# A change to a kernel

A Trainium2 kernel in raw Bass. Each change is traced through the code before it is run; then its result is given, and at the end why.

## The inputs

From the reference program:

~~~python
D_MODEL = 1024
BATCH = 1
SEQ = 256
DEPTH = 2
CHUNK = 64
Q_BLOCK = 128
NORM_EPS = 1e-6
N_MIXERS = 2
N_GDN_LAYERS = (DEPTH + 1) // 2
N_MLA_LAYERS = DEPTH // 2
GDN_K_HEADS = D_MODEL // 128
GDN_V_HEADS = 2 * GDN_K_HEADS
GDN_HEAD_K = 128
GDN_HEAD_V = 128
GDN_CONV = 4
GDN_KEY_DIM = GDN_K_HEADS * GDN_HEAD_K
GDN_VAL_DIM = GDN_V_HEADS * GDN_HEAD_V
GDN_CONV_DIM = 2 * GDN_KEY_DIM + GDN_VAL_DIM
GDN_IN_DIM = GDN_CONV_DIM + GDN_VAL_DIM + 2 * GDN_V_HEADS
MLA_HEADS = D_MODEL // 128
MLA_Q_RANK = 3 * D_MODEL // 8
MLA_KV_RANK = D_MODEL // 4
MLA_NOPE = 128
MLA_ROPE = 64
MLA_V = 128
MLA_IN_DIM = MLA_Q_RANK + MLA_KV_RANK + MLA_ROPE
ROPE_BASE = 10000.0
D_FF = -(-8 * D_MODEL // (3 * 256)) * 256
HEAD_DIM = 64
ROPE_THETA = 10000.0
BLOCK = 128
NEG_INF = -1e30
DA_HEADS = D_MODEL // (2 * HEAD_DIM)
DA_QK = DA_HEADS * 2 * HEAD_DIM
DA_V = DA_HEADS * 2 * HEAD_DIM
WINDOW = 128
SW_HEADS = D_MODEL // HEAD_DIM
SW_KV_HEADS = 4
SW_GROUP = SW_HEADS // SW_KV_HEADS
def setup_inputs(seed=0):
    out = dict(first_inputs(seed))
    for name, value in second_inputs(seed + 1).items():
        if name != "x":
            out[name + "_2"] = value
    return out
def setup_inputs(seed=0):
    import zlib
    import numpy as np
    out = dict(_drawn_inputs(seed))
    spreads = {}
    factors = {'gdn_out_norm': 2.866,
     'mla_q_norm': 8.0,
     'mla_kv_norm': 6.503,
     'ffn_norm_2': 3.323,
     'da_q_norm_2': 5.159,
     'da_k_norm_2': 5.117,
     'da_subln_2': 3.762,
     'kv_norm_2': 8.0,
     'k_norm_2': 8.0,
     'sw_q_norm_2': 8.0,
     'sw_sinks_2': 24.132}
    for name, (base, spread) in spreads.items():
        noise = np.random.default_rng([zlib.crc32(name.encode()), seed]).standard_normal(out[name].shape)
        drawn = base * np.exp(spread * noise) if base else spread * noise
        out[name] = __import__('jax').numpy.asarray(drawn.astype(out[name].dtype))
    for name, factor in factors.items():
        out[name] = (out[name] * factor).astype(out[name].dtype)
    return out
~~~

## The kernel

This version passes the check below. Parts that the changes do not touch are left out, as marked.

~~~python
from contextlib import ExitStack
import math
import concourse.bass as bass
from concourse import mybir
F32 = mybir.dt.float32
F32R = mybir.dt.float32r
I32 = mybir.dt.int32
ALU = mybir.AluOpType
ACT = mybir.ActivationFunctionType
AX_X = mybir.AxisListType.X
P = 128
SEQ = 256
T = SEQ // P
D = 1024
KC = D // P
DFF = 2816
FT = DFF // P
HALF = 512
# ... lines 19 to 29 left out
LH, NOPE, ROPE = 8, 128, 64
QR, KVR = 384, 256
LAT = QR + KVR + ROPE
HD = 64
DA_HEADS, SW_HEADS, SW_KV = 8, 16, 4
# ... lines 35 to 60 left out
class Signals:
    def __init__(self, sem):
# ... lines 63 to 74 left out
        self.dve_step = sem("dve_step")
# ... lines 76 to 96 left out
        self.silu_done = sem("silu_done")
# ... lines 98 to 139 left out
        self.o_psum = sem("o_psum")
# ... lines 141 to 163 left out
class Projection:
    def __init__(self, first, nk):
        self.first, self.nk, self.pieces = first, nk, nk // 2
class FeedForward:
    def __init__(self, f, gu, down):
        self.f, self.gu, self.down = f, gu, down
class Transposes:
    def __init__(self, fills, banks, base, splits):
# ... lines 172 to 179 stand in the diff
        self.max = sem(f"{name}_max")
        self.exps = sem(f"{name}_exps")
        self.pT_psum = sem(f"{name}_pT_psum")
        self.pT = sem(f"{name}_pT")
        self.o_psum = sem(f"{name}_o_psum")
        self.end = sem(f"{name}_end")
class Chain:
    def __init__(self, eng, sem):
        self.eng, self.sem, self.n, self.turn = eng, sem, 0, 0
# ... lines 189 to 192 left out
    def wait(self):
        self.eng.wait_ge(self.sem, self.turn + self.n)
    def begin(self, i, per):
        self.start, self.per = self.n, per
        self.turn = i * per
    def end(self, times):
        assert self.n - self.start == self.per, (self.n - self.start, self.per)
        self.n = self.start + times * self.per
        self.turn = 0
# ... lines 202 to 208 left out
def program(nc, a, out):
    with ExitStack() as ctx:
# ... lines 211 to 215 left out
        B = [ctx.enter_context(nc.psum_tensor(f"bank{i}", [P, HALF], F32)) for i in range(8)]
# ... lines 217 to 221 left out
        with ExitStack() as under:
            arena = under.enter_context(nc.sbuf_tensor("arena", [P, 12288], F32))
        parts = sb("parts", 12288, F32R)
        work = sb("work", 11648)
# ... lines 226 to 229 left out
        small = sb("small", 1024)
# ... lines 231 to 236 left out
        def view(region, at, *shape):
            n = 1
            for d in shape:
                n *= d
            flat = region[:, at:at + n]
            names = "abcd"[:len(shape)]
            if len(shape) == 1:
                return flat
            return flat.rearrange(f"p ({' '.join(names)}) -> p {' '.join(names)}",
                                  **{c: d for c, d in zip(names[1:], shape[1:])})
        def const(name):
            at, cols = CONST[name]
            return consts[:, at:at + cols]
        ident, ones = const("ident"), const("ones")
# ... lines 251 to 254 left out
        def cell(cols):
            at = cells[0]
            cells[0] += cols
            assert cells[0] <= 1024
            return small[:, at:at + cols]
# ... lines 260 to 263 left out
        def add(items):
# ... lines 265 to 299 left out
        STATS = 9
# ... lines 301 to 327 left out
        g_vn, g_vd, g_s, g_r = (view(work, under_as + n * GH * GD, GH, GD) for n in range(4))
# ... lines 329 to 334 left out
        ba = cell(T * 2 * VH).rearrange("p (t n) -> p t n", t=T)
        beta = cell(T * VH).rearrange("p (t n) -> p t n", t=T)
        gl = cell(T * VH).rearrange("p (t n) -> p t n", t=T)
        gcum = cell(T * VH).rearrange("p (t n) -> p t n", t=T)
        ed0 = cell(VH)
        neg_eg1, eg1 = cell(VH), cell(VH)
        tmp32 = [cell(T * VH).rearrange("p (t n) -> p t n", t=T) for _ in range(3)]
        rqk = cell(T * 2 * KH).rearrange("p (t n) -> p t n", t=T)
        oss = cell(T * VH).rearrange("p (t n) -> p t n", t=T)
        l_cat = view(arena, 0, T, LAT)
        l_kr2 = view(arena, 1408, T, 2, ROPE)
        l_krT = view(arena, 1664, SEQ)
        l_qr = view(arena, 1920, T, LH, ROPE)
        l_qnT = view(arena, 2944, LH, SEQ)
        l_knT = view(arena, 4992, LH, SEQ)
# ... lines 350 to 366 stand in the diff
        w_q = view(arena, 0, T, D)
        w_k = view(arena, 4096, T, SW_KV, HD)
        w_v = view(arena, 4608, T, SW_KV * HD)
# ... lines 370 to 381 stand in the diff
        l_qraw = view(work, 10496, T, LH, ROPE)
        def level_mask(n):
            return const("level")[:, n * P:(n + 1) * P].unsqueeze(1).to_broadcast([P, T * GH, P])
# ... lines 385 to 399 left out
        def piece_slot(slots, n):
            k, cols, _ = pieces[n]
# ... lines 402 to 406 left out
        def split_high(act, n, i=0):
# ... lines 408 to 412 left out
            nc.scalar.activation(piece_slot(w_high, n), piece_slot(ring, n), ACT.Copy).then_inc(s.w_hi, 1)
# ... lines 414 to 430 left out
        def transposed(eng, call):
            end = call.base + len(call.fills) - 1
# ... lines 433 to 446 left out
        def empty_banks(eng, call, odd):
            for n, (_, outs) in enumerate(call.fills):
                g = call.base + n
                bank = B[call.banks[n % len(call.banks)]]
                if call.splits >= 0:
                    if odd:
                        eng.wait_ge(s.tp_psum, g + 1)
                        for dst, col, n_cols, by in outs:
                            last = nc.scalar.activation(dst[:, 0, :], bank[:, col:col + n_cols], ACT.Copy,
                                                        scale=1.0 if by is None else by)
# ... lines 457 to 468 left out
                for dst, col, n_cols, by in outs:
                    src = bank[:, col:col + n_cols]
# ... lines 471 to 475 left out
        def pair_fills(source, dst, tiles, by=None):
# ... lines 477 to 483 left out
        def norm_fills(k):
            name, row = NORM_GAINS[k]
            fills = []
            for b in range(KC // 2):
                ins = [(hn[:, t, (2 * b + q) * P:(2 * b + q + 1) * P], q * SEQ + t * P) for q in range(2) for t in range(T)]
                outs = [(hT[:, :, 2 * b + q, :], q * SEQ, SEQ, gain(name, row + 2 * b + q)) for q in range(2)]
                if k == 7:
                    outs += [(hT2[:, :, 2 * b + q, :], q * SEQ, SEQ, gain("kv_norm_2", 2 * b + q)) for q in range(2)]
# ... lines 492 to 498 left out
        tp_qr = add_transposes(pair_fills(lambda t, f: l_qr[:, t, 2 * f:2 * f + 2, :].rearrange("p h n -> p (h n)"), l_qrT, LH // 2), [6, 7])
# ... lines 500 to 502 left out
        tp_dq = add_transposes(pair_fills(lambda t, f: d_qkv[:, t, f * P:(f + 1) * P], d_qT, 8)
                               + pair_fills(lambda t, f: d_qkv[:, t, D + f * P:D + (f + 1) * P], d_kT, 8), [0, 1, 2, 3])
        tp_do = add_transposes(pair_fills(lambda t, f: at_o[:, t, f * P:(f + 1) * P], at_oT, 8, gain("da_subln_2", 0)), [0, 1, 2, 3])
        for k in (6, 7):
            tp_norm[k] = add_transposes(norm_fills(k), [0, 1, 2, 3])
        tp_sq = add_transposes(pair_fills(lambda t, f: w_q[:, t, f * P:(f + 1) * P], w_qT, 8)
# ... lines 509 to 517 stand in the diff
        @block.sync
        def _(sp):
            sp.dma_start(x, a["x"].rearrange("(t p) d -> p t d", p=P)).then_inc(s.x_loaded, 16)
            for n, (k, cols, src) in enumerate(pieces):
                if n >= RING:
                    sp.wait_ge(s.w_lo, n - RING + 1)
                sp.dma_start(piece_slot(ring, n).rearrange("p (k n) -> p k n", k=k), src).then_inc(w_ready[n % RING], 16)
            sp.wait_ge(s.x_ready, T * STATS)
# ... lines 526 to 528 left out
        def _(pe):
            mm = nc.tensor.matmul
            def norm(k):
                m = TURN[k]
                for t in range(T):
# ... lines 534 to 536 left out
                    for n, (ins, _) in enumerate(tp_norm[k].fills):
                        for src, col in ins[t::T]:
                            last = nc.tensor.transpose(B[n][:, col:col + P], src, ident)
# ... lines 540 to 557 left out
            def projection(pr, src, ready=None):
                for n in range(pr.pieces):
# ... lines 560 to 562 left out
                    for t in range(T):
                        for c in range(2):
                            k = 2 * n + c
                            for h in range(2):
                                last = mm3(B[4 + 2 * t + h][:, :], [src[:, b, k, t * P:(t + 1) * P] for b in range(2)],
                                           [w[b][:, c, h * HALF:(h + 1) * HALF] for b in range(2)], k == 0, k == pr.nk - 1)
# ... lines 569 to 571 left out
            def tile_pair(bank, n0, j, i):
                pe.wait_ge(s.w_lo, i * RING + (n0 + j + 1))
                w = [slots[(n0 + j) % SPLIT][:, :].rearrange("p (k n) -> p k n", k=KC) for slots in (w_high, w_low)]
                for q in range(2):
                    for k in range(KC):
                        last = mm3(bank[:, q * SEQ:(q + 1) * SEQ], [w[b][:, k, q * P:(q + 1) * P] for b in range(2)],
                                   [hT[:, b, k, :] for b in range(2)], k == 0, k == KC - 1)
                last.then_inc(s.piece_used, 1)
            def ffn(F):
                def gate_up(j, i):
                    pair = i * 2 + j // 2
                    if j % 2 == 0:
                        pe.wait_ge(s.ffn_act, pair + (F.f * GU + 1))
                    tile_pair(B[j % 4], F.gu, j, i)
# ... lines 586 to 617 stand in the diff
            nc.tensor.transpose(B[1][:, 0:P], work[:, P:2 * P], ident).then_inc(s.table_psum, 1)
            pe.wait_ge(s.table_ready, 2)
            norm(0)
            w = landed(pe, a_ba)
            for t in range(T):
                for k in range(KC):
                    last = mm3(B[4][:, t * 2 * VH:(t + 1) * 2 * VH], [hT[:, b, k, t * P:(t + 1) * P] for b in range(2)],
                               [w[b][:, k, :] for b in range(2)], k == 0, k == KC - 1)
# ... lines 626 to 632 left out
            mm(B[5][:, 0:T * VH], const("cum"), gl.rearrange("p t n -> p (t n)"), start=True, stop=True)
            mm(B[5][:, T * VH:T * VH + VH], ones, gl[:, 0, :], start=True, stop=True).then_inc(s.gcum_psum, 1)
# ... lines 635 to 730 left out
            for c in range(4):
# ... lines 732 to 738 left out
                for t in range(T):
                    for k in range(3):
                        last = mm3(B[4 + c % 2][:, (2 * (c // 2) + t) * P:(2 * (c // 2) + t + 1) * P], [l_cqT[:, b, k, t * P:(t + 1) * P] for b in range(2)],
                                   [w[b][:, k, :, NOPE:NOPE + ROPE] for b in range(2)], k == 0, k == 2)
# ... lines 743 to 757 left out
                last.then_inc(s.piece_used, 1)
            pe.wait_ge(s.qr_ready, 1)
            pe.wait_ge(s.kn_ready, 4)
            pe.wait_ge(s.v_ready, 4)
# ... lines 762 to 770 stand in the diff
            projection(a_lout, at_oT)
            norm(3)
            ffn(ffns[1])
            norm(5)
            for c in range(6):
                by_tokens(a_da + 2 * c, HALF, lambda t: B[(2 * c + t) % 8],
                          lambda t: c >= 4 and pe.wait_ge(s.da_copied, 2 * c + t - 7))
            pe.wait_ge(s.da_roped, 1)
# ... lines 779 to 787 stand in the diff
            projection(a_dout, at_oT)
            norm(6)
            ffn(ffns[2])
            norm(7)
            by_tokens(a_kv, HALF, lambda t: B[t], src=hT2)
            for c in range(2):
                by_tokens(a_swq + 2 * c, HALF, lambda t: B[2 + 2 * c + t])
            pe.wait_ge(s.sw_roped, 1)
# ... lines 796 to 804 stand in the diff
            projection(a_sout, at_oT)
            norm(8)
            ffn(ffns[3])
        @block.scalar
        def _(act):
            f = nc.scalar.activation
            own = Chain(act, s.act_step)
            def norm(k, pr=None):
                f(warm[:, k:k + 1], seed[:, 8:9], ACT.Sqrt)
                for t in range(T):
# ... lines 815 to 818 left out
                    f(hn[:, t, :], x[:, t, :], ACT.Square, accum_out=ssq[:, t:t + 1]).then_inc(s.sq_done, 1)
# ... lines 820 to 824 left out
                    cols = D if t == 0 else HALF
                    f(hn[:, t, 0:cols], x[:, t, 0:cols], ACT.Copy, scale=rstd[:, t:t + 1]).then_inc(s.hn_a, 1)
# ... lines 827 to 838 left out
                turns(act, 2 * GU, gate)
                projection(F.down)
            def projection(pr):
# ... lines 842 to 864 stand in the diff
            for n in range(SPLIT):
                split_high(act, n)
            act.dma_start(consts[:, P:N_CONST], a["consts"][:, P:N_CONST]).then_inc(s.consts_loaded, 16)
            act.dma_start(vectors[:, :], a["vectors"].partition_broadcast(P)).then_inc(s.small_loaded, 16)
            with nc.allow_non_contiguous_dma(reason="two small vectors of positions"):
# ... lines 870 to 876 stand in the diff
            for n, src in enumerate((turn_, ang)):
                for b in range(2):
                    last = f(rope[:, b, n, :, :], src[:, 2 * b:2 * b + 2, :], ACT.Sin)
# ... lines 880 to 883 left out
            own(f(tmp32[1], tmp32[1], ACT.Exp, scale=-1.0))
            f(tmp32[2], ba[:, :, 0:VH], ACT.Exp, scale=-1.0)
            f(alog, alog, ACT.Exp)
            own.wait()
            f(tmp32[1], tmp32[1], ACT.Ln, bias=ones[:, 0:1]).then_inc(s.ba_act, 1)
            def silu(j, i):
# ... lines 890 to 892 left out
                f(qkvT[:, ds(i * (2 * RING) + 2 * j, 2), :].rearrange("p q n -> p (q n)"),
                  cv[:, j, :, :].rearrange("p q n -> p (q n)"), ACT.Silu).then_inc(s.silu_done, 1)
            turns(act, 16, silu)
            act.wait_ge(s.gcum_ready, 1)
            f(ed0, ed0, ACT.Exp)
            f(eg1, gcum[:, 1, :], ACT.Exp).then_inc(s.eg_ready, 1)
            act.wait_ge(s.rqk_inv, 1)
            f(rqk, rqk, ACT.Sqrt).then_inc(s.rqk_sqrt, 1)
            with act.Fori(0, GROUPS) as g:
                act.wait_ge(s.g_end, g + 1)
                f(g_vs.rearrange("p q n -> p (q n)"), qkvT[:, ds(g * GH + 2 * KH, GH), :].rearrange("p q n -> p (q n)"),
                  ACT.Copy).then_inc(s.vs_staged, 1)
# ... lines 905 to 909 left out
                f(g_d.rearrange("p t h n -> p (t h n)"), g_d.rearrange("p t h n -> p (t h n)"), ACT.Exp).then_inc(s.dexp_ready, 1)
# ... lines 911 to 914 left out
                for lv in range(1, LEVELS):
                    for t in range(T):
                        act.wait_ge(s.p_psum, g * (2 * LEVELS - 2) + (2 * (lv - 1) + t + 1))
                        f(g_p[:, t, :, :].rearrange("p h n -> p (h n)"), B[2 + t][:, :], ACT.Copy).then_inc(s.p_ready, 1)
                act.wait_ge(s.s_psum, g + 1)
                f(g_s.rearrange("p h n -> p (h n)"), B[2][:, :], ACT.Copy).then_inc(s.s_ready, 1)
            act.wait_ge(s.g_end, GROUPS + 1)
            for n in range(8):
# ... lines 923 to 926 left out
                for t in range(T):
                    f(gd_z[:, t, (n // 2) * HALF:(n // 2 + 1) * HALF], B[4 + (n - 1 + t) % 4][:, :], ACT.Silu).then_inc(s.z_silu, 1)
# ... lines 929 to 968 left out
            for c in range(2):
                used(act, a_kvup + c)
                split_high(act, a_kvup + c + SPLIT)
                for n in range(2):
                    m = 2 * c + n
                    f(l_knT[:, 2 * m:2 * m + 2, :].rearrange("p h n -> p (h n)"), B[[6, 7, 0, 1][m]][:, :], ACT.Copy).then_inc(s.kn_ready, 1)
# ... lines 975 to 982 left out
            for n in range(12):
                used(act, a_da + n)
                split_high(act, a_da + n + SPLIT)
                if n % 2:
                    for t in range(T):
                        f(d_qkv[:, t, (n // 2) * HALF:(n // 2 + 1) * HALF], B[(n - 1 + t) % 8][:, :], ACT.Copy).then_inc(s.da_copied, 1)
# ... lines 989 to 991 left out
            f(lam[:, 0:2], lam[:, 0:2], ACT.Exp).then_inc(s.lam_ready, 1)
# ... lines 993 to 1001 left out
            for n in range(6):
# ... lines 1003 to 1006 left out
                for t in range(T):
                    if n == 1:
                        f(w_k[:, t, :, :].rearrange("p h n -> p (h n)"), B[t][:, 0:256], ACT.Copy)
                        f(w_v[:, t, :], B[t][:, 256:512], ACT.Copy).then_inc(s.sw_copied, 1)
                    else:
                        f(w_q[:, t, (n // 2 - 1) * HALF:(n // 2) * HALF], B[n - 1 + t][:, :], ACT.Copy).then_inc(s.sw_copied, 1)
# ... lines 1013 to 1021 left out
        def _(dve):
            v = nc.vector
            own = Chain(dve, s.dve_step)
            ts, tt, stt = v.tensor_scalar, v.tensor_tensor, v.scalar_tensor_tensor
            def norm(k, pr=None):
                for t in range(T):
# ... lines 1028 to 1043 left out
                    v.reciprocal(inv[:, t:t + 1], inv[:, t:t + 1]).then_inc(s.inv_done, 1)
                if k == STATS:
                    return
                if k == FINAL:
                    for t in range(T):
                        dve.wait_ge(s.rstd_done, 2 * k + t + 1)
                        stt(x[:, t, :], x[:, t, :], rstd[:, t:t + 1], gfin, ALU.mult, ALU.mult).then_inc(s.x_ready, 1)
# ... lines 1051 to 1054 left out
                ts(hn[:, 1, HALF:D], x[:, 1, HALF:D], rstd[:, 1:2], None, ALU.mult).then_inc(s.hn_v, 1)
# ... lines 1056 to 1061 left out
            def ffn(F):
                def product(j, i):
                    used(dve, F.gu + j, i)
                    split_low(dve, F.gu + j + SPLIT, i)
                    if j % 2:
                        pair = i * 2 + j // 2
                        dve.wait_ge(s.ffn_sg, pair + (F.f * GU + 1))
                        at = sg[:, j // 2, :]
                        tt(at, at, B[j][:, :], ALU.mult).then_inc(s.ffn_prod, 1)
# ... lines 1071 to 1104 stand in the diff
                    for t in range(T):
                        sq = scratch[:, 0:n * d].rearrange("p (g n) -> p g n", n=d)
                        own(tt(sq, src(t), src(t), ALU.mult))
                        own.wait()
                        own(v.reduce_sum(hss[:, at:at + n], sq, AX_X))
                        own.wait()
                        at += n
                own(ts(hss[:, 0:at], hss[:, 0:at], 1.0 / d, EPS, ALU.mult, ALU.add))
                own.wait()
                v.reciprocal(hss[:, 0:at], hss[:, 0:at]).then_inc(s.hss_inv, 1)
            def scaled(parts, d, gains_of=None):
                at = 0
                for n_part, (src, n) in enumerate(parts):
                    for t in range(T):
                        own(tt(src(t), src(t), hss[:, at:at + n].unsqueeze(2).to_broadcast([P, n, d]), ALU.mult))
                        at += n
                own.wait()
                if gains_of:
                    for n_part, (src, n) in enumerate(parts):
                        g = gains_of[n_part]
                        m = g.shape[1] // d
                        for t in range(T):
                            if m == 1:
                                own(tt(src(t), src(t), g.unsqueeze(1).to_broadcast([P, n, d]), ALU.mult))
                            else:
                                at4 = src(t).rearrange("p (h c) n -> p h (c n)", c=m)
                                own(tt(at4, at4, g.unsqueeze(1).to_broadcast([P, n // m, m * d]), ALU.mult))
                    own.wait()
            def rotate(x1, x2, o1, o2, table, t, n):
# ... lines 1134 to 1136 left out
                for q, (xx, yy) in enumerate([(x1, c), (x2, si), (x2, c), (x1, si)]):
                    own(tt(m[q], xx, yy, ALU.mult))
                own.wait()
                own(tt(o1, m[0], m[1], ALU.subtract))
                own(tt(o2, m[2], m[3], ALU.add))
                own.wait()
            own(v.memset(seed, 0.0))
            own.wait()
            v.memset(seed[:, 16:17], 0.0).then_inc(s.seeded, 1)
            for n in range(4):
                v.memset(seed[:, 20 + n:21 + n], 0.0).then_inc(s.conv_done, 1)
            for n in range(2):
# ... lines 1149 to 1155 stand in the diff
            dve.wait_ge(s.table_psum, 1)
            own(v.tensor_copy(gains[:, :], B[0][:, 0:N_GAINS]))
            own.wait()
            sub = gain("da_subln_2", 0)
            ts(sub, sub, 1.0 - LAMBDA_INIT, None, ALU.mult).then_inc(s.table_ready, 1)
# ... lines 1161 to 1164 left out
            def conv(j, i):
                if j == 0:
                    own.begin(i, 7 * RING)
# ... lines 1168 to 1170 left out
                dve.wait_ge(s.silu_done, i * RING + (j + 1))
                at = i * (2 * RING) + 2 * j
                for q in range(2):
                    own(ts(c[:, q, :], bank[:, q, :], cw[:, TAPS - 1, ds(at + q, 1)], None, ALU.mult))
# ... lines 1175 to 1192 left out
            stt(tmp32[1], tmp32[0], -1.0, tmp32[0], ALU.mult, ALU.max).then_inc(s.ba_abs, 1)
# ... lines 1194 to 1198 left out
            stt(gl, tmp32[0], -1.0, alog.unsqueeze(1).to_broadcast([P, T, VH]), ALU.mult, ALU.mult).then_inc(s.gl_ready, 1)
# ... lines 1200 to 1204 left out
            tt(ed0, B[5][:, T * VH:T * VH + VH], gcum[:, 0, :], ALU.subtract).then_inc(s.gcum_ready, 1)
# ... lines 1206 to 1210 left out
            v.reciprocal(rqk, rqk).then_inc(s.rqk_inv, 1)
# ... lines 1212 to 1214 left out
            with dve.Fori(0, GROUPS) as g:
# ... lines 1216 to 1219 left out
                v.tensor_copy(g_ks.rearrange("p q n -> p (q n)"),
                              qkvT[:, ds(g * GA + KH, GA), :].rearrange("p q n -> p (q n)")).then_inc(s.ks_staged, 1)
# ... lines 1222 to 1253 left out
                stt(y8, y8, -1.0, ident.unsqueeze(1).to_broadcast([P, T * GH, P]), ALU.mult, ALU.add).then_inc(s.y0_ready, 1)
                dve.wait_ge(s.y0_ready, g + 1)
                dve.wait_ge(s.x0_ready, g + 1)
                for lv in range(1, LEVELS):
                    for t in range(T):
# ... lines 1259 to 1263 left out
                        tt(yt, yt, B[6 + t][:, :], ALU.subtract).then_inc(s.xy_ready, 1)
# ... lines 1265 to 1279 left out
                dve.wait_ge(s.o_psum, g * 2 + 1)
# ... lines 1281 to 1286 left out
                dve.wait_ge(s.o_psum, g * 2 + 2)
# ... lines 1288 to 1295 left out
            for n in range(8):
# ... lines 1297 to 1302 left out
                elif n == 4:
# ... lines 1304 to 1306 left out
                    v.reciprocal(oss, oss).then_inc(s.oss_inv, 1)
# ... lines 1308 to 1312 left out
            for c in range(4):
                dve.wait_ge(s.z_silu, 2 * c + 2)
                at = slice(c * HALF, (c + 1) * HALF)
                tt(gd_o[:, :, at], gd_o[:, :, at], gd_z[:, :, at], ALU.mult).then_inc(s.og_ready, 1)
# ... lines 1317 to 1327 left out
            v.reciprocal(lss, lss).then_inc(s.lss_inv, 1)
# ... lines 1329 to 1335 left out
            for t in range(T):
                own(ts(l_cat[:, t, 0:QR], l_cat[:, t, 0:QR], lss[:, t:t + 1], None, ALU.mult))
                last = ts(l_cat[:, t, QR:QR + KVR], l_cat[:, t, QR:QR + KVR], lss[:, T + t:T + t + 1], None, ALU.mult)
            last.then_inc(s.latn_ready, 1)
            dve.wait_ge(s.lat_hi, 1)
            for dst, bank, at, by in latents():
                last = stt(dst[:, 1, :], B[bank][:, at:at + SEQ], by, dst[:, 0, :].bitcast(F32), ALU.mult, ALU.subtract)
# ... lines 1343 to 1346 left out
            for t in range(T):
                pairs = l_qraw[:, t, :, :].rearrange("p h (n two) -> p h two n", two=2)
                o = l_qr[:, t, :, :].rearrange("p h (n two) -> p h two n", two=2)
                rotate(pairs[:, :, 0, :], pairs[:, :, 1, :], o[:, :, 0, :], o[:, :, 1, :], 0, t, LH)
            v.memset(seed[:, 30:31], 0.0).then_inc(s.qr_ready, 1)
            for c in range(2):
                used(dve, a_kvup + c)
                split_low(dve, a_kvup + c + SPLIT)
# ... lines 1355 to 1361 stand in the diff
                        last = ts(at_o[:, t, ds(i * 256 + j * 128, 128)], B[6][:, (2 * t + j) * 128:(2 * t + j + 1) * 128],
                                  erec[:, n:n + 1], None, ALU.mult)
                last.then_inc(lat_rounds.end, 1)
            attention(lat_rounds, lat_write)
# ... lines 1366 to 1374 left out
            parts = [(lambda t, at=at: d_qkv[:, t, at:at + D].rearrange("p (g n) -> p g n", n=HD), 16) for at in (0, D)]
            lengths(parts, HD)
            dve.wait_ge(s.hss_ready, 1)
            scaled(parts, HD, [vector("da_q_norm_2"), vector("da_k_norm_2")])
            for src, n in parts:
                for t in range(T):
                    rotate(src(t)[:, :, 0:32], src(t)[:, :, 32:64], src(t)[:, :, 0:32], src(t)[:, :, 32:64], 1, t, n)
            for n in range(2):
                own(tt(lam_row[:, 128 * n:128 * n + 64], lam_row[:, 128 * n:128 * n + 64], lam_row[:, 128 * n + 64:128 * n + 128], ALU.mult))
            own.wait()
            for n in range(2):
                last = v.reduce_sum(lam[:, n:n + 1], lam_row[:, 128 * n:128 * n + 64], AX_X)
            last.then_inc(s.da_roped, 1)
            empty_banks(dve, tp_dq, 0)
            dve.wait_ge(s.lam_ready, 1)
            own(tt(lam[:, 2:3], lam[:, 1:2], lam[:, 0:1], ALU.subtract))
# ... lines 1391 to 1397 stand in the diff
                own.wait()
                for t in range(T):
                    last = stt(at_o[:, t, ds(i * 128, 128)], B[6][:, (2 * t + 1) * 128:(2 * t + 2) * 128], erec[:, 2 + t:3 + t],
                               at_o[:, t, ds(i * 128, 128)], ALU.mult, ALU.add)
                last.then_inc(da_rounds.end, 1)
            attention(da_rounds, da_write)
            dve.wait_ge(da_rounds.end, DA_HEADS + 1)
            parts = [(lambda t: at_o[:, t, :].rearrange("p (g n) -> p g n", n=128), 8)]
            lengths(parts, 128)
            dve.wait_ge(s.hss_ready, 2)
            scaled(parts, 128)
            v.memset(seed[:, 31:32], 0.0).then_inc(s.da_normed, 1)
# ... lines 1410 to 1417 left out
            parts = [(lambda t: w_q[:, t, :].rearrange("p (g n) -> p g n", n=HD), 16), (lambda t: w_k[:, t, :, :], SW_KV)]
            lengths(parts, HD)
            dve.wait_ge(s.hss_ready, 3)
            scaled(parts, HD, [vector("sw_q_norm_2"), vector("k_norm_2")])
            for t in range(T):
                q = parts[0][0](t)
                rotate(q[:, :, 0:32], q[:, :, 32:64], q[:, :, 0:32], q[:, :, 32:64], 1, t, 16)
                k = w_k[:, t, :, :]
                rotate(k[:, :, 0:32], k[:, :, 32:64], w_k2[:, t, :, 0, 0:32], w_k2[:, t, :, 0, 32:64], 1, t, SW_KV)
                last = v.tensor_copy(w_k2[:, t, :, 1, :], w_k2[:, t, :, 0, :])
                if t == 0:
# ... lines 1429 to 1435 stand in the diff
                        last = ts(at_o[:, t, ds(i * 128 + j * HD, HD)], B[6][:, (2 * t + j) * HD:(2 * t + j + 1) * HD],
                                  erec[:, n:n + 1], None, ALU.mult)
                last.then_inc(sw_rounds.end, 1)
            attention(sw_rounds, sw_write, lambda h: sinks[:, ds(h, 1)])
# ... lines 1440 to 1443 left out
            norm(STATS, ffns[3].down)
        @block.gpsimd
        def _(pool):
            gp = nc.gpsimd
            own = Chain(pool, s.pool_step)
            ts, tt, copy = gp.tensor_scalar, gp.tensor_tensor, gp.tensor_copy
# ... lines 1450 to 1453 left out
            for n in range(4):
                own(ts(ang[:, n, :], const("inv_freq"), posf[:, n:n + 1], None, ALU.mult))
# ... lines 1456 to 1474 left out
            ts(ang, ang, PI_IN, -PI_IN, ALU.min, ALU.max).then_inc(s.angles, 1)
            with pool.Fori(0, KH) as i:
                pool.wait_ge(s.silu_done, i + 5)
                heads2 = qkvT[:, ds(i * 2, 2), :]
                tt(squares[:, ds(i * 2, 2), :], heads2, heads2, ALU.mult).then_inc(s.squares_done, 1)
            pool.wait_ge(s.silu_done, 4 + 16)
            pool.wait_ge(s.gl_ready, 1)
            with pool.Fori(0, GROUPS) as g:
                own.begin(g, LEVELS - 1)
                pool.wait_ge(s.g_end, g + 1)
                for t in range(T):
                    last = tt(g_gu[:, t, :, :], const("cum").unsqueeze(1).to_broadcast([P, GH, P]),
                              gl[:, t, ds(g * GH, GH)].unsqueeze(2).to_broadcast([P, GH, P]), ALU.mult)
                last.then_inc(s.gu_ready, 1)
                copy(g_qs.rearrange("p q n -> p (q n)"), qkvT[:, ds(g * GA, GA), :].rearrange("p q n -> p (q n)")).then_inc(s.qs_staged, 1)
                pool.wait_ge(s.dexp_ready, g + 1)
                d8 = g_d.rearrange("p t h n -> p (t h) n")
                tt(d8, d8, const("incl").unsqueeze(1).to_broadcast([P, T * GH, P]), ALU.mult).then_inc(s.d_ready, 1)
                pool.wait_ge(s.at_ready, g + 1)
                for lv in range(1, LEVELS):
                    if lv > 2:
                        pool.wait_ge(s.p_psum, g * (2 * LEVELS - 2) + 2 * (lv - 2))
                    tt(g_as[:, lv % 2, :, :, :].rearrange("p t h n -> p (t h) n"), g_at.rearrange("p t h n -> p (t h) n"),
                       level_mask(lv), ALU.mult).then_inc(s.as_ready, 1)
            def hidden(F, pair, turn):
                pool.wait_ge(s.ffn_prod, pair + (F.f * GU + 1))
                high, low = (aT[:, b, ds(pair * 2, 2), :].rearrange("p q n -> p (q n)") for b in range(2))
                copy(high, sg[:, turn, :]).then_inc(s.ffn_hi, 1)
                pool.wait_ge(s.ffn_hi, pair + (F.f * GU + 1))
                tt(low, sg[:, turn, :], high.bitcast(F32), ALU.subtract).then_inc(s.ffn_act, 1)
            def ffn(F):
                with pool.Fori(0, GU // 2) as i:
                    for turn in range(2):
# ... lines 1508 to 1532 stand in the diff
_PLAIN = ["x", "ffn_w_gate_up", "ffn_w_down", "w_gate_up_2", "w_down_2", "w_kv_2"]
def constants():
    import numpy as np
# ... lines 1536 to 1538 left out
        at, cols = CONST[name]
        out[:, at:at + cols] = value
    put("ident", np.eye(P))
# ... lines 1542 to 1547 left out
    for name, seen in (("mask_mla", k // CHUNK <= q // CHUNK), ("mask_da", k <= q), ("mask_sw", (k <= q) & (k > q - P))):
# ... lines 1549 to 1577 left out
~~~

## The check

Each version is built for the chip and then run in the instruction-level simulator with its race detector on. The run must end, and the outputs must be finite and agree with the reference within bounds. A version can fail by a data race, a semaphore race, a deadlock, NaN or inf, wrong values, a read of memory that it has not written, or a refusal by the build. The simulator fills memory that was never written with NaN and refuses most reads of bytes that still belong to an earlier tile.

## Change 1, to the kernel above

~~~diff
--- before.py
+++ after.py
@@ -172,8 +172,8 @@
         self.fills, self.banks, self.base = fills, banks, base
         self.splits = splits
 class Rounds:
-    def __init__(self, sem, name, rounds, unroll, scale, mask, dv, steps):
-        self.rounds, self.unroll, self.scale, self.mask, self.dv = rounds, unroll, scale, mask, dv
+    def __init__(self, sem, name, rounds, scale, mask, dv, steps):
+        self.rounds, self.scale, self.mask, self.dv = rounds, scale, mask, dv
         self.steps = steps
         self.staged = sem(f"{name}_staged")
         self.scores = sem(f"{name}_scores")
@@ -350,17 +350,19 @@
         l_v = view(arena, 7040, T, LH * 128)
         l_cqT = view(parts, 9088, 2, QR // P, SEQ)
         l_ckvT = view(parts, 10624, 2, KVR // P, SEQ)
-        l_qrT = view(work, 6400, LH // 2, SEQ)
+        l_qrT = view(work, 7936, LH // 2, SEQ)
         lss = cell(2 * T)
         at_o = view(work, 0, T, D)
         at_oT = view(parts, 0, 2, 8, SEQ)
-        at_q = view(work, 4096, 2, SEQ)
-        at_qr = view(work, 4608, SEQ)
+        at_q = view(work, 4096, 2, 2, SEQ)
+        at_qr = view(work, 5120, 2, SEQ)
         at_k = at_qr
-        at_s = view(work, 4864, 2, 3 * P)
-        at_pT = view(work, 5632, 2, 3 * P)
-        nmax, esum, erec = cell(4), cell(4), cell(4)
+        at_s = view(work, 5632, 2, 2, 3 * P)
+        at_pT = view(work, 7168, 2, 3 * P)
+        nmax, esum, esink, erecs = ([cell(4) for _ in range(2)] for _ in range(4))
         scratch = view(work, 6400, 4096)
+        qk_sq = view(work, 6400, 2, T, HALF)
+        rot = view(work, 8448, 4, T, HALF // 2)
         d_qkv = view(arena, 0, T, 3072)
         d_qT = view(arena, 6144, 8, SEQ)
         d_kT = view(arena, 8192, 8, SEQ)
@@ -370,12 +372,11 @@
         w_k2 = view(arena, 5120, T, SW_KV, 2, HD)
         w_qT = view(arena, 6144, 8, SEQ)
         w_kT = view(arena, 10240, SW_KV, SEQ)
-        hT2 = view(parts, 0, 2, KC, SEQ)
+        hT2 = view(parts, 2048, 2, KC, SEQ)
         hss = cell(64)
         lam = cell(4)
-        warm = cell(STATS)
+        warm = cell(STATS + 4)
         seed = cell(32)
-        esink = cell(4)
         posf = cell(4)
         rotary = view(work, 11264, 3, 2 * T, 32)
         ang, turn_, m1 = rotary[:, 0, :, :], rotary[:, 1, :, :], rotary[:, 2, :, :]
@@ -509,9 +510,9 @@
                                + pair_fills(lambda t, f: w_k2[:, t, f, :, :].rearrange("p a n -> p (a n)"), w_kT, SW_KV), [0, 1, 2, 3])
         tp_so = add_transposes(pair_fills(lambda t, f: at_o[:, t, f * P:(f + 1) * P], at_oT, 8), [0, 1, 2, 3])
         tp_norm[8] = add_transposes(norm_fills(8), [0, 1, 2, 3])
-        lat_rounds = Rounds(sem, "la", LH // 2, 1, (NOPE + ROPE) ** -0.5, const("mask_mla"), 128, 7)
-        da_rounds = Rounds(sem, "da", DA_HEADS, 1, HD ** -0.5, const("mask_da"), 128, 10)
-        sw_rounds = Rounds(sem, "sw", SW_HEADS // 2, 2, HD ** -0.5, const("mask_sw"), HD, 10)
+        lat_rounds = Rounds(sem, "la", LH // 2, (NOPE + ROPE) ** -0.5, const("mask_mla"), 128, 7)
+        da_rounds = Rounds(sem, "da", DA_HEADS, HD ** -0.5, const("mask_da"), 128, 10)
+        sw_rounds = Rounds(sem, "sw", SW_HEADS // 2, HD ** -0.5, const("mask_sw"), HD, 10)
         def ds(start, size):
             return bass.ds(start, size)
         block = ctx.enter_context(nc.Block())
@@ -586,32 +587,40 @@
                 turns(pe, 2 * GU, gate_up)
                 projection(F.down, aT, lambda n: pe.wait_ge(s.ffn_act, F.f * GU + n + 3))
             def attention(A, q, k, v):
-                def round_(u, g):
-                    i = g * A.unroll + u
+                def scores(u, i):
                     pe.wait_ge(A.staged, i + 1)
                     for j in range(2):
                         for t in range(T):
-                            terms = list(zip(q(j, t), k(j, t, g, u)))
+                            terms = list(zip(q(u, j, t), k(u, j, t, i)))
                             for n, (lhs, rhs) in enumerate(terms):
-                                last = mm(B[j][:, t * P:t * P + (t + 1) * P], lhs, rhs, start=(n == 0), stop=(n == len(terms) - 1))
+                                last = mm(B[2 * u + j][:, t * P:t * P + (t + 1) * P], lhs, rhs, start=(n == 0), stop=(n == len(terms) - 1))
                         last.then_inc(A.scores, 1)
+                def turned(u, i):
                     for j in range(2):
                         pe.wait_ge(A.exps, i * 2 + (j + 1))
                         for n in range(3):
-                            last = nc.tensor.transpose(B[4 + j][:, n * P:(n + 1) * P], at_s[:, j, n * P:(n + 1) * P], ident)
+                            last = nc.tensor.transpose(B[4 + j][:, n * P:(n + 1) * P], at_s[:, u, j, n * P:(n + 1) * P], ident)
                         last.then_inc(A.pT_psum, 1)
+                def values(u, i, g):
                     pe.wait_ge(A.end, i + 1)
                     for j in range(2):
                         pe.wait_ge(A.pT, i * 2 + (j + 1))
                         for t in range(T):
                             for kt in range(t + 1):
                                 last = mm(B[6][:, (2 * t + j) * A.dv:(2 * t + j + 1) * A.dv],
-                                          at_pT[:, j, (t + kt) * P:(t + kt + 1) * P], v(j, kt, g, u),
+                                          at_pT[:, j, (t + kt) * P:(t + kt + 1) * P], v(j, kt, i, g),
                                           start=(kt == 0), stop=(kt == t))
                     last.then_inc(A.o_psum, 1)
-                with pe.Fori(0, A.rounds // A.unroll) as g:
-                    for u in range(A.unroll):
-                        round_(u, g)
+                for u in range(2):
+                    scores(u, u)
+                with pe.Fori(0, A.rounds // 2 - 1) as g:
+                    for u in range(2):
+                        turned(u, g * 2 + u)
+                        scores(u, g * 2 + (u + 2))
+                        values(u, g * 2 + u, g)
+                for u in range(2):
+                    turned(u, A.rounds - 2 + u)
+                    values(u, A.rounds - 2 + u, A.rounds // 2 - 1)
             pe.wait_ge(s.ident_loaded, 16)
             pe.wait_ge(s.rows_loaded, 16 * 2)
             nc.tensor.transpose(B[0][:, 0:N_GAINS], work[0:N_GAINS, 0:P], ident[0:N_GAINS, 0:N_GAINS]).then_inc(s.table_psum, 1)
@@ -762,9 +771,9 @@
             fill_banks(pe, tp_qr)
             transposed(pe, tp_qr)
             attention(lat_rounds,
-                      lambda j, t: (at_q[:, j, t * P:(t + 1) * P], at_qr[64 * j:64 * j + 64, t * P:(t + 1) * P]),
-                      lambda j, t, g, u: (l_knT[:, ds(g * 2 + j, 1), 0:(t + 1) * P], l_krT[64 * j:64 * j + 64, 0:(t + 1) * P]),
-                      lambda j, kt, g, u: l_v[:, kt, ds(g * 256 + 128 * j, 128)])
+                      lambda u, j, t: (at_q[:, u, j, t * P:(t + 1) * P], at_qr[64 * j:64 * j + 64, u, t * P:(t + 1) * P]),
+                      lambda u, j, t, i: (l_knT[:, ds(i * 2 + j, 1), 0:(t + 1) * P], l_krT[64 * j:64 * j + 64, 0:(t + 1) * P]),
+                      lambda j, kt, i, g: l_v[:, kt, ds(i * 256 + 128 * j, 128)])
             pe.wait_ge(lat_rounds.end, LH // 2 + 1)
             fill_banks(pe, tp_lo)
             transposed(pe, tp_lo)
@@ -779,9 +788,9 @@
             fill_banks(pe, tp_dq)
             transposed(pe, tp_dq)
             attention(da_rounds,
-                      lambda j, t: (at_q[64 * j:64 * j + 64, 0, t * P:(t + 1) * P],),
-                      lambda j, t, g, u: (at_k[64 * j:64 * j + 64, 0:(t + 1) * P],),
-                      lambda j, kt, g, u: d_qkv[:, kt, ds(g * 128 + 2 * D, 128)])
+                      lambda u, j, t: (at_q[64 * j:64 * j + 64, u, 0, t * P:(t + 1) * P],),
+                      lambda u, j, t, i: (at_k[64 * j:64 * j + 64, u, 0:(t + 1) * P],),
+                      lambda j, kt, i, g: d_qkv[:, kt, ds(i * 128 + 2 * D, 128)])
             pe.wait_ge(s.da_normed, 1)
             fill_banks(pe, tp_do)
             transposed(pe, tp_do)
@@ -796,9 +805,9 @@
             fill_banks(pe, tp_sq)
             transposed(pe, tp_sq)
             attention(sw_rounds,
-                      lambda j, t: (at_q[64 * j:64 * j + 64, 0, t * P:(t + 1) * P],),
-                      lambda j, t, g, u: (at_k[64 * j:64 * j + 64, 0:(t + 1) * P],),
-                      lambda j, kt, g, u: w_v[:, kt, ds(g * HD, HD)])
+                      lambda u, j, t: (at_q[64 * j:64 * j + 64, u, 0, t * P:(t + 1) * P],),
+                      lambda u, j, t, i: (at_k[64 * j:64 * j + 64, u, 0:(t + 1) * P],),
+                      lambda j, kt, i, g: w_v[:, kt, ds(g * HD, HD)])
             pe.wait_ge(sw_rounds.end, SW_HEADS // 2 + 1)
             fill_banks(pe, tp_so)
             transposed(pe, tp_so)
@@ -842,23 +851,24 @@
                 for n in range(pr.pieces - 1):
                     split_high(act, pr.first + n + SPLIT)
             def attention(A, sink=None):
-                with act.Fori(0, A.rounds // A.unroll) as g:
-                    for u in range(A.unroll):
-                        i = g * A.unroll + u
-                        act.wait_ge(A.max, i + 2)
-                        for j in range(2):
-                            if sink:
-                                for t in range(T):
-                                    n = 2 * j + t
-                                    f(esink[:, n:n + 1], sink(i * 2 + j), ACT.Exp, bias=nmax[:, n:n + 1])
+                def round_(u, i):
+                    act.wait_ge(A.max, i + 3)
+                    for j in range(2):
+                        if sink:
                             for t in range(T):
                                 n = 2 * j + t
-                                at = at_s[:, j, t * P:t * P + (t + 1) * P]
-                                last = f(at, at, ACT.Exp, bias=nmax[:, n:n + 1], accum_out=esum[:, n:n + 1])
-                            last.then_inc(A.exps, 1)
-                        for j in range(2):
-                            act.wait_ge(A.pT_psum, i * 2 + (j + 1))
-                            f(at_pT[:, j, :], B[4 + j][:, 0:3 * P], ACT.Copy).then_inc(A.pT, 1)
+                                f(esink[u][:, n:n + 1], sink(i * 2 + j), ACT.Exp, bias=nmax[u][:, n:n + 1])
+                        for t in range(T):
+                            n = 2 * j + t
+                            at = at_s[:, u, j, t * P:t * P + (t + 1) * P]
+                            last = f(at, at, ACT.Exp, bias=nmax[u][:, n:n + 1], accum_out=esum[u][:, n:n + 1])
+                        last.then_inc(A.exps, 1)
+                    for j in range(2):
+                        act.wait_ge(A.pT_psum, i * 2 + (j + 1))
+                        f(at_pT[:, j, :], B[4 + j][:, 0:3 * P], ACT.Copy).then_inc(A.pT, 1)
+                with act.Fori(0, A.rounds // 2) as g:
+                    for u in range(2):
+                        round_(u, g * 2 + u)
             act.dma_start(consts[:, 0:P], a["consts"][:, 0:P]).then_inc(s.ident_loaded, 16)
             act.dma_start(work[0:N_GAINS, 0:P], a["gain_rows"]).then_inc(s.rows_loaded, 16)
             act.dma_start(work[:, P:2 * P], a["gdn_conv_w"].rearrange("k (t n) -> (k t) n", n=P)).then_inc(s.rows_loaded, 16)
@@ -870,7 +880,7 @@
                 act.dma_start(posi[:, :], a["both_positions"].rearrange("(t p) -> p t", p=P)).then_inc(s.small_loaded, 16)
             act.wait_ge(s.seeded, 1)
             for n in range(4):
-                f(seed[:, n:n + 1], seed[:, 8 + n:9 + n], ACT.Copy).then_inc(s.silu_done, 1)
+                f(warm[:, STATS + n:STATS + n + 1], seed[:, 8 + n:9 + n], ACT.Copy).then_inc(s.silu_done, 1)
             act.wait_ge(s.table_ready, 2)
             norm(0)
             act.wait_ge(s.angles, 1)
@@ -1071,34 +1081,38 @@
                 turns(dve, 2 * GU, product)
                 projection(F.down)
             def attention(A, write, sink=None):
-                with dve.Fori(0, A.rounds // A.unroll) as g:
-                    for u in range(A.unroll):
-                        i = g * A.unroll + u
-                        if u == 0:
-                            own.begin(g, A.steps * A.unroll)
-                        n0 = own.n
-                        for j in range(2):
-                            dve.wait_ge(A.scores, i * 2 + (j + 1))
-                            own(stt(at_s[:, j, :], B[j][:, 0:3 * P], A.scale, A.mask, ALU.mult, ALU.add))
+                def masked(u, i):
+                    for j in range(2):
+                        dve.wait_ge(A.scores, i * 2 + (j + 1))
+                        own(stt(at_s[:, u, j, :], B[2 * u + j][:, 0:3 * P], A.scale, A.mask, ALU.mult, ALU.add))
+                        own.wait()
+                        for t in range(T):
+                            n = 2 * j + t
+                            own(v.reduce_max(nmax[u][:, n:n + 1], at_s[:, u, j, t * P:t * P + (t + 1) * P], AX_X))
+                        if sink:
                             own.wait()
-                            for t in range(T):
-                                n = 2 * j + t
-                                own(v.reduce_max(nmax[:, n:n + 1], at_s[:, j, t * P:t * P + (t + 1) * P], AX_X))
-                            if sink:
-                                own.wait()
-                                own(ts(nmax[:, 2 * j:2 * j + 2], nmax[:, 2 * j:2 * j + 2], sink(i * 2 + j), None, ALU.max))
+                            own(ts(nmax[u][:, 2 * j:2 * j + 2], nmax[u][:, 2 * j:2 * j + 2], sink(i * 2 + j), None, ALU.max))
+                    own.wait()
+                    ts(nmax[u], nmax[u], -1.0, None, ALU.mult).then_inc(A.max, 1)
+                def finished(u, i):
+                    dve.wait_ge(A.exps, i * 2 + 2)
+                    if sink:
+                        own(tt(esum[u], esum[u], esink[u], ALU.add))
                         own.wait()
-                        ts(nmax, nmax, -1.0, None, ALU.mult).then_inc(A.max, 1)
-                        dve.wait_ge(A.exps, i * 2 + 2)
-                        if sink:
-                            own(tt(esum, esum, esink, ALU.add))
-                            own.wait()
-                        own(v.reciprocal(erec, esum))
-                        own.wait()
-                        dve.wait_ge(A.o_psum, i + 1)
-                        write(g, u, i)
-                        assert own.n - n0 == A.steps, own.n - n0
-                own.end(A.rounds // A.unroll)
+                    own(v.reciprocal(erecs[u], esum[u]))
+                    own.wait()
+                    dve.wait_ge(A.o_psum, i + 1)
+                    write(erecs[u], i)
+                for u in range(2):
+                    masked(u, u)
+                with dve.Fori(0, A.rounds // 2 - 1) as g:
+                    own.begin(g, 2 * A.steps)
+                    for u in range(2):
+                        finished(u, g * 2 + u)
+                        masked(u, g * 2 + (u + 2))
+                own.end(A.rounds // 2 - 1)
+                for u in range(2):
+                    finished(u, A.rounds - 2 + u)
             def lengths(parts, d):
                 at = 0
                 for src, n in parts:
@@ -1149,7 +1163,8 @@
                 v.memset(seed[:, 24 + n:25 + n], 0.0).then_inc(s.ffn_act, 1)
             v.memset(seed[:, 26:27], 0.0).then_inc(s.g_end, 1)
             for n, A in enumerate((lat_rounds, da_rounds, sw_rounds)):
-                v.memset(seed[:, 4 + n:5 + n], 0.0).then_inc(A.max, 1)
+                for u in range(2):
+                    v.memset(seed[:, 2 + 2 * n + u:3 + 2 * n + u], 0.0).then_inc(A.max, 1)
                 v.memset(seed[:, 27 + n:28 + n], 0.0).then_inc(A.end, 1)
             for n in range(SPLIT):
                 split_low(dve, n)
@@ -1355,7 +1370,7 @@
                 for t in range(T):
                     v.tensor_copy(l_v[:, t, c * HALF:(c + 1) * HALF], B[2 + 2 * t + c][:, :]).then_inc(s.v_ready, 1)
             empty_banks(dve, tp_qr, 0)
-            def lat_write(g, u, i):
+            def lat_write(erec, i):
                 for j in range(2):
                     for t in range(T):
                         n = 2 * j + t
@@ -1391,7 +1406,7 @@
             own.wait()
             own(ts(lam[:, 3:4], lam[:, 2:3], -LAMBDA_INIT, None, ALU.add))
             own.wait()
-            def da_write(g, u, i):
+            def da_write(erec, i):
                 own(ts(erec[:, 2:4], erec[:, 2:4], lam[:, 3:4], None, ALU.mult))
                 for t in range(T):
                     own(ts(at_o[:, t, ds(i * 128, 128)], B[6][:, (2 * t) * 128:(2 * t + 1) * 128], erec[:, t:t + 1], None, ALU.mult))
@@ -1429,7 +1444,7 @@
                     own(last)
             last.then_inc(s.sw_roped, 1)
             empty_banks(dve, tp_sq, 0)
-            def sw_write(g, u, i):
+            def sw_write(erec, i):
                 for j in range(2):
                     for t in range(T):
                         n = 2 * j + t
@@ -1508,25 +1523,25 @@
                         hidden(F, i * 2 + turn, turn)
                 hidden(F, GU - 1, 0)
             def stage(A, copies):
-                with pool.Fori(0, A.rounds // A.unroll) as g:
-                    for u in range(A.unroll):
-                        i = g * A.unroll + u
+                with pool.Fori(0, A.rounds // 2) as g:
+                    for u in range(2):
+                        i = g * 2 + u
                         pool.wait_ge(A.max, i + 1)
-                        for dst, src in copies(i, g):
+                        for dst, src in copies(u, i, g):
                             last = copy(dst, src)
                         last.then_inc(A.staged, 1)
             ffn(ffns[0])
             transposed(pool, tp_qr)
             pool.wait_ge(s.qup_copied, 4)
-            stage(lat_rounds, lambda i, g: [(at_q, l_qnT[:, ds(i * 2, 2), :]), (at_qr, l_qrT[:, ds(i, 1), :].rearrange("p a n -> p (a n)"))])
+            stage(lat_rounds, lambda u, i, g: [(at_q[:, u, :, :], l_qnT[:, ds(i * 2, 2), :]), (at_qr[:, u, :], l_qrT[:, ds(i, 1), :].rearrange("p a n -> p (a n)"))])
             ffn(ffns[1])
             transposed(pool, tp_dq)
-            stage(da_rounds, lambda i, g: [(at_q[:, 0, :], d_qT[:, ds(i, 1), :].rearrange("p a n -> p (a n)")),
-                                           (at_k, d_kT[:, ds(i, 1), :].rearrange("p a n -> p (a n)"))])
+            stage(da_rounds, lambda u, i, g: [(at_q[:, u, 0, :], d_qT[:, ds(i, 1), :].rearrange("p a n -> p (a n)")),
+                                           (at_k[:, u, :], d_kT[:, ds(i, 1), :].rearrange("p a n -> p (a n)"))])
             ffn(ffns[2])
             transposed(pool, tp_sq)
-            stage(sw_rounds, lambda i, g: [(at_q[:, 0, :], w_qT[:, ds(i, 1), :].rearrange("p a n -> p (a n)")),
-                                           (at_k, w_kT[:, ds(g, 1), :].rearrange("p a n -> p (a n)"))])
+            stage(sw_rounds, lambda u, i, g: [(at_q[:, u, 0, :], w_qT[:, ds(i, 1), :].rearrange("p a n -> p (a n)")),
+                                           (at_k[:, u, :], w_kT[:, ds(g, 1), :].rearrange("p a n -> p (a n)"))])
             ffn(ffns[3])
 _LAYERS = ["gdn_w_in", "gdn_conv_w", "gdn_w_out", "mla_w_in", "mla_w_q_up", "mla_w_kv_up", "mla_w_out", "da_w_qkv_2",
            "da_w_o_2", "sw_w_q_2", "sw_w_o_2"]
~~~

### Trace

**Step 1. The hunks in order.**
- `Rounds`: `unroll` is dropped.
- Views: `l_qrT` moves to work 7936. `at_q`, `at_qr` and `at_s` gain a `u` axis, and `at_pT` moves to 7168. `nmax`, `esum`, `esink` and `erecs` become pairs. `qk_sq` and `rot` are new.
- `hT2` moves to parts 2048. `warm` grows by 4 and the single `esink` goes.
- `Rounds` calls: argument removed.
- PE `attention`: split into `scores`, `turned` and `values`; scores go to `B[2 * u + j]`.
- Three PE callers: new lambda arguments.
- ACT `attention`: waits `A.max` at `i + 3`; `silu_done` seeds now write `warm`.
- DVE `attention`: `masked`/`finished`, two rounds ahead, new Chain bounds.
- Seeds: two `A.max` increments per attention, columns `2 + 2 * n + u`.
- Writers: take `erec`. Pool `stage`: indexes `u`.

**Step 2. Work layout.** `at_o` is 0..2048. `at_q` is 4096 + 2·2·256 = 5120, `at_qr` ends at 5632, `at_s` at 5632 + 2·2·384 = 7168, `at_pT` at 7168 + 768 = 7936, and `l_qrT` at 7936 + 4·256 = 8960. No two overlap. `l_qraw` starts at 10496. `qk_sq` ends at 8448 and `rot` at 10496; no printed line uses either.

Does `scratch` (6400..10496) clash with `at_s[u=1]`, `at_pT` or `l_qrT`? Rotations into scratch end with `own.wait()`, and `qr_ready`, `da_roped` and `sw_roped` follow. Transposes, staging and scores come after those. After the differential attention, `lengths(parts, 128)` writes scratch, but DVE has by then passed `dve.wait_ge(A.o_psum, i + 1)` for the last round, which PE reaches only after reading `at_s` and `at_pT`. That closes it.

**Step 3. Small cells.** The pairs take 32 columns against 16 before, and `warm` adds 4, so growth is 20 columns. The other cells are partly left out; `assert cells[0] <= 1024` guards the total, which cannot be formed. `warm` has 13 columns, so the ACT seeds write 9..12, inside it. They read seed columns 8..11 after `s.seeded`. DVE now writes seed 2..7, and the printed ACT seeding no longer writes `seed`. No conflict there.

**Step 4. `hT2` at parts 2048..6144.** `arena` is released before `parts` is allocated, with equal size, so the two may share bytes; `l_v` ends at 9088, exactly where `l_cqT` starts, which fits that reading. Then `hT2` would cover `w_k` (4096..4608), `w_v` (4608..5120) and `w_k2` (5120..6144). Could ACT write `w_k` while PE still reads `hT2`? The copy takes `B[t]`, the finished sum of `by_tokens(a_kv, HALF, lambda t: B[t], src=hT2)`, and occurs at `n == 1`, the second piece. The lines holding its wait and `by_tokens` are left out. The analogous printed loop does `used(act, a_da + n)` before copying, once per piece. A finished sum for `B[0]` needs both pieces, and a per-piece signal after both `t` covers both token tiles. The later `a_swq` products on PE read `hT`, not `hT2`. `w_k2` is written later still. Before that, the `aT` reads of `ffns[2]` finish before norm 7 can fill `hT2`. No fault shows, though one wait is unseen.

**Step 5. Semaphore counts, first trips.** `A.max` is seeded to 2. Pool stages round 0 at 1, round 1 at 2, round 2 at 3. `masked(0)` makes 3, `masked(1)` makes 4. ACT round 0 waits 3, round 1 waits 4, so each sees its own `nmax`. All these increments are DVE's, in one in-order stream, so no wait can be met by a rival.

PE: `scores(0)`, `scores(1)`, `turned(0)` (exps 1, 2), `scores(2)` (staged 3), `values(0)` (end 1, pT 1, 2), `turned(1)` (exps 3, 4), `scores(3)`, `values(1)` (end 2). DVE: `masked(0)`, `masked(1)`, `finished(0)` (exps 2, o_psum 1), `masked(2)` (scores 5, 6), `finished(1)`, `masked(3)`. Staged 3 needs max 3, from `masked(0)`; `values(0)` needs only ACT. `values(1)` needs end 2, from `finished(0)`, whose o_psum 1 precedes on PE. No cycle appears.

**Step 6. Last trips.** Latent has 4 rounds: one loop trip, then rounds 2 and 3 in the epilogue. DA and SW have 8: three trips, g=2 scoring 6 and 7, then the epilogue for 6 and 7. ACT and Pool run `A.rounds // 2` trips, all rounds. SW values use g = 3 in the epilogue, the KV head for rounds 6 and 7; Pool stages `w_kT` with the same g. The final waits of 5 and 9 equal one seed plus the rounds.

**Step 7. Chain counts.** Latent: 2·3 + 1 = 7. DA: 7 + 3 = 10. SW: 2·4 + 2 = 10. One trip finishes two rounds and masks two, so `2 * A.steps` fits the assertion. The prologue's masks count before `begin`; `end` sets `start + times * per`, and the epilogue counts on with turn 0. Waits such as `turn + n` are exact in every trip.

**Step 8. Double-buffer reuse.** `at_q[u]` is rewritten for round i+2 after max i+3, hence after `masked(i)` consumed the scores. The same chain protects `B[2u+j]`. `at_s[u]` and `nmax[u]` are rewritten by `masked(i+2)`, after `finished(i)` saw exps 2i+2 and o_psum i+1. `esum[u]` and `esink[u]` are rewritten by ACT only after max i+5, following the reciprocal.

`at_pT` has one copy. Can ACT's round 1 copy overtake `values(0)`? Formerly DVE's o_psum wait stood in that path; now it does not. ACT waits `A.pT_psum` 3, raised by `turned(1)`, issued after `values(0)`. The Trainium skill's TensorE page states that MATMULs start and complete in program order, so this increment implies those reads ended. Conversely `turned(1)` rewrites B4 and B5 after `values(0)` waited pT 1 and 2, so ACT's reads are over. B6 waits `A.end`.

**Step 9. Banks 2 and 3 at entry.** For latent, DVE's `l_v` copies read banks 2..5, and PE waits `v_ready` 4; `kn_ready` 4 covers 0, 1, 6, 7. For DA and SW the transposes use banks 0..3, and both PE and Pool call `transposed` before scores. Row tiles: the scores of j=0 always write even banks and those of j=1 odd banks, so halves 0 and 64 of DA and SW never meet in one bank, the hazard the skill's PSUM page warns of.

**Step 10. Operands.** Pool copies stay SBUF to SBUF. `ds` receives plain integers in prologue and epilogue, with the same shapes. `erec` is a parameter in all three writers. In `da_write` the scaled columns 2..3 are read after `own.wait()`.

**Step 11. Weighing.** No printed line gives a fault. The riskiest access is the single `at_pT` refilled while an older round's values may run; `act.wait_ge(A.pT_psum, i * 2 + (j + 1))` closes it through PE order. The moved `hT2` and the hidden cell total are the residual doubt. The forecast is a pass.

Verdict before the run: it passes the check (chance of passing: 84 in 100).

### Result

The version passed the check.

## Why change 1 passed

A near version failed with a data race:

~~~text
RaceCondition: Single-core race (core 0)
WRITE(small) without proper synchronization with prior op READ(small) which is DVE instruction #718, but this WRITE is only synchronized with DVE instructions through #717.
Prior Instruction I-8187 : DVE TensorScalarPtr wait:S[la_o_psum]>=3 out=[dt.float32@work_set+512:[[11648, 128], [1, 128]]] in=[dt.float32@bank6_set:[[512, 128], [1, 128]], dt.float32@small_set+402:[[1024, 128], [1, 1]]] op0=AluOpType.mult reverse0=False op1=AluOpType.bypass reverse1=False apply_transpose=False is_tensor_scalar_addr=False is_scalar_tensor_tensor=False is_tensor_tensor_scan=False negate_second_output=False 
[cut]
~~~

From that version to this one:

~~~diff
--- before.py
+++ after.py
@@ -360,6 +360,5 @@
         at_s = view(work, 5632, 2, 2, 3 * P)
         at_pT = view(work, 7168, 2, 3 * P)
-        nmax, esum, esink = ([cell(4) for _ in range(2)] for _ in range(3))
-        erec = cell(4)
+        nmax, esum, esink, erecs = ([cell(4) for _ in range(2)] for _ in range(4))
         scratch = view(work, 6400, 4096)
         qk_sq = view(work, 6400, 2, T, HALF)
@@ -1101,8 +1100,8 @@
                         own(tt(esum[u], esum[u], esink[u], ALU.add))
                         own.wait()
-                    own(v.reciprocal(erec, esum[u]))
+                    own(v.reciprocal(erecs[u], esum[u]))
                     own.wait()
                     dve.wait_ge(A.o_psum, i + 1)
-                    write(i)
+                    write(erecs[u], i)
                 for u in range(2):
                     masked(u, u)
@@ -1372,5 +1371,5 @@
                     v.tensor_copy(l_v[:, t, c * HALF:(c + 1) * HALF], B[2 + 2 * t + c][:, :]).then_inc(s.v_ready, 1)
             empty_banks(dve, tp_qr, 0)
-            def lat_write(i):
+            def lat_write(erec, i):
                 for j in range(2):
                     for t in range(T):
@@ -1408,5 +1407,5 @@
             own(ts(lam[:, 3:4], lam[:, 2:3], -LAMBDA_INIT, None, ALU.add))
             own.wait()
-            def da_write(i):
+            def da_write(erec, i):
                 own(ts(erec[:, 2:4], erec[:, 2:4], lam[:, 3:4], None, ALU.mult))
                 for t in range(T):
@@ -1446,5 +1445,5 @@
             last.then_inc(s.sw_roped, 1)
             empty_banks(dve, tp_sq, 0)
-            def sw_write(i):
+            def sw_write(erec, i):
                 for j in range(2):
                     for t in range(T):
~~~

The weak place is the epilogue, `for u in range(2): finished(u, A.rounds - 2 + u)`, where two `finished` calls run back to back with no `masked` between. `lat_write`'s `ts(at_o...)` lines read `erec` and are not passed through `own`; only the last raises `A.end`. The next round's reciprocal therefore follows them with no wait on them.

The near version had one `erec = cell(4)`. Its message names that read: a DVE multiply behind `S[la_o_psum]>=3` writing `work_set+512`, which is round 2, j=0, t=0 (2·256). The later write is synchronized only through #717, one short of #718. That write is cut from the message; it is likely round 3's `v.reciprocal(erec, esum[u])`.

`own(v.reciprocal(erecs[u], esum[u]))` keeps it right: round 3 writes `erecs[1]`, last read by `finished(1)`. Between them come `masked(3)` and `finished(2)` with their `own.wait()`s. In the loop `masked` always separated the two; in the old kernel the next round's mask and its waits did.

The rule, from the message: a DVE write over cells that an earlier DVE instruction reads must be synchronized with it.

On a chip. No chip run of this version is shown, and a pass in the simulator leaves that open.

The trace in hindsight. The forecast was right. The recounts hold: offsets 5120, 5632, 7168, 7936, 8960; small-cell growth 16 + 4 = 20; steps 7, 10, 10; final waits 5, 9, 9.

Step 8 lists the double buffers `at_q`, `at_s`, `nmax`, `esum`, `esink` but omits `erecs`, the buffer on which the near version failed, and step 10 checks only that `erec` is a parameter and that `da_write` waits before it reads the scaled columns. Step 8 does close `at_pT` soundly through `A.pT_psum`.

Steps 3 and 4 rested on left-out lines: the cell total, `used`, `by_tokens`, and a guess that `arena` and `parts` share bytes. The pass settles those for the check only.

To carry over. When a loop is software-pipelined, look at the epilogue for stages that become adjacent, and check each small result buffer whose readers are outside the engine's own wait chain before the next stage overwrites it.
